# A change to a kernel

A Trainium2 kernel in Tile for eight cores. Each change is traced through the code before it is run; then its result is given, and at the end why.

## The inputs

From the reference program:

~~~python
D_MODEL = 1024
BATCH = 1
SEQ = 512
DEPTH = 1
HEAD_DIM = 64
N_HEADS_SB = 8
N_HEADS_MB = 8
D_SB = N_HEADS_SB * HEAD_DIM
D_MB = N_HEADS_MB * HEAD_DIM
D_MIX = D_SB + D_MB
D_PLE = 256
SB_QBLOCK = 128
MOBA_BLOCK = 256
MOBA_TOPK = 3
MOBA_QCHUNK = 16
RMS_EPS = 1e-6
kernel_name = "hybrid_stickbreak_moba_layer"
_first_inputs = setup_float32
_narrow_inputs = setup_float32
_drawn_inputs = setup_float32
def setup_float32(seed: int = 0) -> dict:
    key = jax.random.key(0)
    ks = jax.random.split(key, 11)
    f32 = jnp.float32
    x = jax.random.normal(ks[0], (BATCH, SEQ, D_MODEL), f32)
    p = jax.random.normal(ks[1], (DEPTH, BATCH, SEQ, D_PLE), f32)
    w_in = jax.random.normal(ks[2], (DEPTH, D_MODEL, 4 * D_MIX), f32) * D_MODEL ** -0.5
    g_mix = 1.0 + 0.02 * jax.random.normal(ks[3], (DEPTH, D_MODEL), f32)
    g_out_sb = 1.0 + 0.02 * jax.random.normal(ks[4], (DEPTH, D_SB), f32)
    g_out_mb = 1.0 + 0.02 * jax.random.normal(ks[5], (DEPTH, D_MB), f32)
    w_out = jax.random.normal(ks[6], (DEPTH, D_MIX, D_MODEL), f32) * D_MIX ** -0.5
    w_ple = jax.random.normal(ks[7], (DEPTH, D_PLE, D_MODEL), f32) * D_PLE ** -0.5
    g_ple = 1.0 + 0.02 * jax.random.normal(ks[8], (DEPTH, D_MODEL), f32)
    w_ple_gate = jax.random.normal(ks[9], (DEPTH, D_MODEL, D_MODEL), f32) * D_MODEL ** -0.5
    g_final = 1.0 + 0.02 * jax.random.normal(ks[10], (D_MODEL,), f32)
    return {"x": x, "p": p, "w_in": w_in, "g_mix": g_mix, "g_out_sb": g_out_sb,
            "g_out_mb": g_out_mb, "w_out": w_out, "w_ple": w_ple, "g_ple": g_ple,
            "w_ple_gate": w_ple_gate, "g_final": g_final}
def setup_float32(seed=0):
    import zlib
    import numpy as np
    out = dict(_first_inputs(seed))
    spreads = {}
    factors = {'g_mix': 3.78, 'g_out_sb': 8.0, 'g_out_mb': 8.0, 'g_ple': 8.0, 'g_final': 2.927}
    for name, (base, spread) in spreads.items():
        noise = np.random.default_rng([zlib.crc32(name.encode()), seed]).standard_normal(out[name].shape)
        drawn = base * np.exp(spread * noise) if base else spread * noise
        out[name] = jnp.asarray(drawn.astype(out[name].dtype))
    for name, factor in factors.items():
        out[name] = (out[name] * factor).astype(out[name].dtype)
    return out
def setup_float32(seed=0):
    out = dict(_narrow_inputs(seed))
    wider = {'g_out_sb': 4.62, 'g_out_mb': 4.48, 'g_ple': 12.0, 'g_final': 3.29}
    for name, times in wider.items():
        mean = out[name].mean()
        out[name] = (mean + times * (out[name] - mean)).astype(out[name].dtype)
    return out
def setup_float32(seed=0):
    import zlib
    import numpy as np
    out = dict(_drawn_inputs(seed))
    spreads = {}
    factors = {}
    for name, (base, spread) in spreads.items():
        noise = np.random.default_rng([zlib.crc32(name.encode()), seed]).standard_normal(out[name].shape)
        drawn = base * np.exp(spread * noise) if base else spread * noise
        out[name] = jnp.asarray(drawn.astype(out[name].dtype))
    for name, factor in factors.items():
        out[name] = (out[name] * factor).astype(out[name].dtype)
    return out
def setup_inputs():
    return {k: jnp.asarray(v).astype(jnp.bfloat16) for k, v in setup_float32(0).items()}
~~~

## The kernel

This version passes the check below.

~~~python
import ml_dtypes
import numpy as np
from concourse import bass, mybir
from concourse.dve_ops import TENSOR_TENSOR_REDUCE_ADD_MAX
BF = mybir.dt.bfloat16
F32 = mybir.dt.float32
ACT = mybir.ActivationFunctionType
ALU = mybir.AluOpType
NEG = -1.0e30
EPS = 1e-6
GROUPS = [list(range(8))]
def input_shard_spec():
    return {"p": (None, None, ("core_a", "core_b", "hbm"), None)}
def _const_table():
    a = np.arange(128)
    ident = (a[:, None] == a[None, :]).astype(np.float32)
    ntri = np.where(a[:, None] >= a[None, :], -1.0, 0.0)
    mask_s = np.where(a[None, :] > a[:, None], 0.0, NEG)
    mask_m = np.where(a[None, :] >= a[:, None], 0.0, NEG)
    mask_q = np.where(a[None, :] <= a[:, None], 0.0, NEG)
    blk = np.stack([a < 64, a >= 64], 1).astype(np.float32)
    return np.concatenate([ident, ntri, mask_s, mask_m, mask_q, blk], 1).astype(ml_dtypes.bfloat16)
def _pair_table():
    a = np.arange(128)
    return (a[:, None] % 64 == a[None, :] % 64).astype(np.float32)
def _slope_table():
    a = np.arange(128)
    out = np.zeros((8, 128, 8), np.float32)
    for h in range(8):
        s = 2.0 ** -(h + 1)
        for jt in range(4):
            out[h, :, jt] = s * (128 * jt + a)
        out[h, :, 4] = s
    return out
def kernel(tc, ins, outs):
    nc = tc.nc
    x, p, w_in = ins["x"][0], ins["p"][0, 0], ins["w_in"][0]
    g_mix, g_sb, g_mb = ins["g_mix"], ins["g_out_sb"], ins["g_out_mb"]
    w_out, w_ple, g_ple = ins["w_out"][0], ins["w_ple"][0], ins["g_ple"]
    w_gate, g_final, out = ins["w_ple_gate"][0], ins["g_final"], outs[0][0]
    ctab = nc.inline_tensor(_const_table(), name="ctab")
    ptab = nc.inline_tensor(_pair_table(), name="ptab")
    stab = nc.inline_tensor(_slope_table(), name="stab")
    with tc.sbuf_pool(name="sb", bufs=1) as sb, tc.psum_pool(name="pp", bufs=8) as pp:
        def bank(dt=F32):
            return pp.tile([128, 512 if dt == F32 else 1024], dt, name="ps", tag="ps")
        nc.scalar.preload_act_table_set("natural_log_exp_and_others")
        grows = sb.tile([17, 128], BF, name="grows")
        nc.scalar.dma_start(out=grows[0:8, :], in_=g_mix[0].rearrange("(k p) -> k p", p=128))
        xt = sb.tile([128, 4, 1024], BF, name="xt")
        for t in range(4):
            nc.sync.dma_start(out=xt[:, t, :], in_=x[bass.ts(t, 128), :])
        con = sb.tile([128, 642], BF, name="con")
        nc.scalar.dma_start(out=con[:], in_=ctab[:, :])
        ident, ntri = con[:, 0:128], con[:, 128:256]
        mask_m, mask_q, blk = con[:, 384:512], con[:, 512:640], con[:, 640:642]
        pid = nc.sync.partition_id()
        wv = w_in.rearrange("(k p) (g c) -> p k g c", p=128, g=8)
        wt = sb.tile([128, 4, 8, 2, 64], BF, name="wt")
        for n in range(4):
            for half in range(2):
                nc.sync.dma_start(
                    out=wt[:, n, :, half, :],
                    in_=wv[:, :, n + 4 * half, bass.ds(pid * 64, 64)],
                )
        pida = nc.scalar.partition_id()
        slope = sb.tile([128, 8], F32, name="slope")
        nc.scalar.dma_start(out=slope[:], in_=stab[bass.ds(pida, 1), :, :].rearrange("o p c -> (o p) c"))
        nc.scalar.dma_start(out=grows[8:16, :], in_=g_ple[0].rearrange("(k p) -> k p", p=128))
        nc.scalar.dma_start(out=grows[16:17, 0:64], in_=g_sb[:, bass.ds(pida * 64, 64)])
        nc.scalar.dma_start(out=grows[16:17, 64:128], in_=g_mb[:, bass.ds(pida * 64, 64)])
        ones = sb.tile([128, 128], BF, name="ones")
        nc.gpsimd.memset(ones[:], 1.0)
        nones = sb.tile([128, 128], BF, name="nones")
        nc.gpsimd.memset(nones[:], -1.0)
        idb = sb.tile([128, 128], BF, name="idb")
        nc.gpsimd.affine_select(out=idb[:], in_=ones[:], pattern=[[-1, 128]], compare_op=ALU.is_equal,
                                fill=0.0, base=0, channel_multiplier=1)
        one32 = sb.tile([1, 1], F32, name="one32")
        nc.gpsimd.memset(one32[:], 1.0)
        epst = sb.tile([128, 1], F32, name="epst")
        nc.gpsimd.memset(epst[:], EPS)
        half_neg = sb.tile([128, 2], F32, name="half_neg")
        nc.gpsimd.memset(half_neg[:], -0.5)
        mask_s = sb.tile([128, 512], BF, name="mask_s")
        nc.gpsimd.memset(mask_s[:], 0.0)
        nc.gpsimd.tensor_copy(mask_s[:, 0:128], con[:, 256:384])
        ks = sb.tile([128, 512], BF, name="ks")
        km = sb.tile([128, 512], BF, name="km")
        nc.gpsimd.memset(ks[64:128, :], 0.0)
        nc.gpsimd.memset(km[0:64, :], 0.0)
        vs = sb.tile([128, 4, 128], BF, name="vs")
        vm = sb.tile([128, 4, 128], BF, name="vm")
        nc.gpsimd.memset(vs[:], 0.0)
        nc.gpsimd.memset(vm[:], 0.0)
        kidx = sb.tile([128, 512], F32, name="kidx")
        nc.gpsimd.iota(kidx[:], [[1, 512]], base=0, channel_multiplier=0, allow_small_or_imprecise_dtypes=True)
        alib = sb.tile([128, 512], F32, name="alib")
        nc.gpsimd.tensor_scalar(alib[:], kidx[:], slope[:, 4:5], None, op0=ALU.mult)
        bias1 = []
        for t in range(4):
            bt = sb.tile([128, 128 * (t + 1)], F32, name=f"bias1_{t}")
            if t:
                nc.gpsimd.tensor_copy(bt[:, 0:128 * t], alib[:, 0:128 * t])
            nc.gpsimd.tensor_add(bt[:, 128 * t:], alib[:, bass.ts(t, 128)], mask_q)
            bias1.append(bt)
        xres = sb.tile([128, 512], BF, name="xres")
        prow = sb.tile([64, 256], BF, name="prow")
        wo = sb.tile([128, 8, 1024], BF, name="wo")
        wple = sb.tile([128, 2, 1024], BF, name="wple")
        wg = sb.tile([128, 8, 1024], BF, name="wg")
        gf = sb.tile([128, 512], BF, name="gf")
        pair = sb.tile([128, 128], F32, name="pair")
        nc.sync.dma_start(out=prow[:], in_=p)
        nc.sync.dma_start(out=wple[:], in_=w_ple.rearrange("(k p) n -> p k n", p=128))
        for h in range(2):
            for r4 in range(2):
                nc.sync.dma_start(
                    out=wo[64 * h:64 * h + 64, 4 * r4:4 * r4 + 4, :],
                    in_=w_out[512 * h + 256 * r4:512 * h + 256 * r4 + 256, :].rearrange("(r p) n -> p r n", p=64))
        for h in range(2):
            nc.sync.dma_start(out=xres[64 * h:64 * h + 64, :],
                              in_=x[bass.ds(pid * 64, 64), 512 * h:512 * h + 512])
        nc.sync.dma_start(out=pair[:], in_=ptab[:, :])
        for q in range(4):
            nc.sync.dma_start(out=wg[:, 2 * q:2 * q + 2, :],
                              in_=w_gate[256 * q:256 * q + 256, :].rearrange("(k p) n -> p k n", p=128))
        for h in range(2):
            nc.sync.dma_start(out=gf[64 * h:64 * h + 64, :],
                              in_=g_final[512 * h:512 * h + 512].unsqueeze(0).to_broadcast([64, 512]))
        gps = bank(BF)
        gcol = sb.tile([128, 17], F32, name="gcol")
        nc.tensor.transpose(gps[:, 0:8], grows[0:8, :], idb[0:8, 0:8])
        nc.vector.tensor_copy(gcol[:, 0:8], gps[:, 0:8])
        xg = sb.tile([128, 8, 512], BF, name="xg")
        sq = sb.tile([128, 8, 512], BF, name="sq")
        ssb = bank()
        for t in range(4):
            tp = bank(BF)
            for k in range(8):
                nc.tensor.transpose(tp[:, bass.ts(k, 128)], xt[:, t, bass.ts(k, 128)], idb[:])
            tp3 = tp[:].rearrange("p (k s) -> p k s", k=8)
            nc.vector.tensor_mul(xg[:, :, bass.ts(t, 128)], tp3,
                                 gcol[:, 0:8].unsqueeze(2).to_broadcast([128, 8, 128]))
            nc.scalar.activation(sq[:, :, bass.ts(t, 128)], tp3, ACT.Square)
            for k in range(8):
                nc.tensor.matmul(ssb[:, bass.ts(t, 128)], ones[:], sq[:, k, bass.ts(t, 128)],
                                 start=(k == 0), stop=(k == 7))
        lnm = sb.tile([128, 512], F32, name="lnm")
        rsb = sb.tile([128, 512], F32, name="rsb")
        nc.scalar.activation(lnm[:], ssb[:], ACT.Ln, bias=epst[:], scale=1.0 / 1024)
        nc.scalar.activation(rsb[:], lnm[:], ACT.Exp, scale=-0.5)
        def proj_t(n):
            ps = bank()
            for k in range(8):
                nc.tensor.matmul(ps[:], wt[:, n, k].rearrange("p a b -> p (a b)"), xg[:, k, :],
                                 start=(k == 0), stop=(k == 7))
            return ps
        qps = proj_t(0)
        qt = sb.tile([128, 512], BF, name="qt")
        nc.vector.scalar_tensor_tensor(qt[:], qps[:], 0.125, rsb[:], op0=ALU.mult, op1=ALU.mult)
        kps = proj_t(1)
        nc.vector.tensor_mul(ks[0:64, :], kps[0:64, :], rsb[0:64, :])
        nc.vector.tensor_mul(km[64:128, :], kps[64:128, :], rsb[64:128, :])
        zt, sp = [None] * 4, [None] * 4
        for jt in (3, 2, 1, 0):
            n = 512 - 128 * jt
            zp = bank()
            nc.tensor.matmul(zp[:, 0:n], ks[:, bass.ts(jt, 128)], qt[:, 128 * jt:], start=True, stop=True)
            zt[jt] = sb.tile([128, n], BF, name=f"zt{jt}")
            nc.vector.tensor_add(zt[jt][:], zp[:, 0:n], mask_s[:, 0:n])
            sp[jt] = sb.tile([128, n], BF, name=f"sp{jt}")
            nc.scalar.activation(sp[jt][:], zt[jt][:], ACT.Softplus)
        mrow = sb.tile([128, 4], F32, name="mrow")
        dm = sb.tile([128, 4, 128], BF, name="dm")
        for t in (3, 2, 1, 0):
            n = 128 * (t + 1)
            s1 = bank()
            nc.tensor.matmul(s1[:, 0:n], qt[:, bass.ts(t, 128)], km[:, 0:n], start=True, stop=True)
            junk = sb.tile([128, n], BF, name=f"junk{t}")
            nc.vector.custom_op(TENSOR_TENSOR_REDUCE_ADD_MAX, out=junk[:], in0=s1[:, 0:n], in1=bias1[t][:],
                                s0=-3.0e38, s1=1.0, accum_out=mrow[:, t:t + 1])
            nc.vector.tensor_scalar(dm[:, t, :], idb[:], mrow[:, t:t + 1], None, op0=ALU.mult)
        rcp = bank()
        rcol = sb.tile([128, 4], F32, name="rcol")
        for t in range(4):
            nc.tensor.transpose(rcp[:, t:t + 1], rsb[0:1, bass.ts(t, 128)], one32[:])
        nc.vector.tensor_copy(rcol[:], rcp[:, 0:4])
        vps = bank()
        for t in range(4):
            for k in range(8):
                nc.tensor.matmul(vps[:, bass.ts(t, 128)], xg[:, k, bass.ts(t, 128)],
                                 wt[:, 2, k].rearrange("p a b -> p (a b)"), start=(k == 0), stop=(k == 7))
        v4 = vps[:].rearrange("p (t c) -> p t c", t=4)
        rc4 = rcol[:].unsqueeze(2).to_broadcast([128, 4, 64])
        nc.vector.tensor_mul(vs[:, :, 0:64], v4[:, :, 0:64], rc4)
        nc.vector.tensor_mul(vm[:, :, 64:128], v4[:, :, 64:128], rc4)
        zps = proj_t(3)
        zr = sb.tile([128, 512], F32, name="zr")
        nc.vector.tensor_mul(zr[:], zps[:], rsb[:])
        pt = [None] * 4
        omb = bank()
        for jt in (0, 1, 2, 3):
            n = 512 - 128 * jt
            s2 = bank()
            nc.tensor.matmul(s2[:, 0:n], km[:, bass.ts(jt, 128)], qt[:, 128 * jt:], start=True, stop=False)
            nc.tensor.matmul(s2[:, 0:n], nones[:], dm[:, jt:, :].rearrange("p t c -> p (t c)"), start=False, stop=False)
            nc.tensor.matmul(s2[:, 0:128], ident, mask_m, start=False, stop=True)
            pt[jt] = sb.tile([128, n], BF, name=f"pt{jt}")
            nc.scalar.activation(pt[jt][:], s2[:, 0:n], ACT.Exp, bias=slope[:, jt:jt + 1])
            nc.tensor.matmul(omb[:, 128 * jt:], vm[:, jt, :], pt[jt][:], start=(jt == 0), stop=(jt == 3))
        lps = bank()
        for t in range(4):
            for jt in range(t + 1):
                nc.tensor.matmul(lps[:, t:t + 1], pt[jt][:, 128 * (t - jt):128 * (t - jt) + 128], ones[:, 0:1],
                                 start=(jt == 0), stop=(jt == t))
        rl = sb.tile([128, 4], F32, name="rl")
        nc.vector.reciprocal(rl[:], lps[:, 0:4])
        drl = sb.tile([128, 4, 128], BF, name="drl")
        for t in range(4):
            nc.vector.tensor_scalar(drl[:, t, :], idb[:], rl[:, t:t + 1], None, op0=ALU.mult)
        rlb = bank()
        nc.tensor.matmul(rlb[:], ones[:], drl[:].rearrange("p t c -> p (t c)"), start=True, stop=True)
        rls = sb.tile([128, 512], F32, name="rls")
        nc.vector.tensor_copy(rls[64:128, :], rlb[64:128, :])
        on = sb.tile([128, 512], F32, name="on")
        osq = sb.tile([128, 512], BF, name="osq")
        nc.vector.tensor_mul(on[64:128, :], omb[64:128, :], rls[64:128, :])
        nc.scalar.activation(osq[64:128, :], on[64:128, :], ACT.Square)
        wts = [None] * 4
        osb = bank()
        for jt in (3, 2, 1, 0):
            n = 512 - 128 * jt
            e = bank()
            nc.tensor.matmul(e[:, 0:n], ident, zt[jt][:], start=True, stop=False)
            nc.tensor.matmul(e[:, 0:n], ntri, sp[jt][:], start=False, stop=(jt == 3))
            for lt in range(jt + 1, 4):
                nc.tensor.matmul(e[:, 128 * (lt - jt):n], nones[:], sp[lt][:], start=False, stop=(lt == 3))
            wts[jt] = sb.tile([128, n], BF, name=f"wts{jt}")
            nc.scalar.activation(wts[jt][:], e[:, 0:n], ACT.Exp)
        for jt in (0, 1, 2, 3):
            nc.tensor.matmul(osb[:, 128 * jt:], vs[:, jt, :], wts[jt][:], start=(jt == 0), stop=(jt == 3))
        th = sb.tile([128, 512], F32, name="th")
        nc.scalar.activation(th[:], zr[:], ACT.Tanh, scale=0.5)
        u = sb.tile([128, 512], F32, name="u")
        nc.vector.scalar_tensor_tensor(u[:], th[:], 1.0, zr[:], op0=ALU.add, op1=ALU.mult)
        nc.tensor.transpose(gps[:, 32:41], grows[8:17, :], idb[8:17, 8:17]) if False else None
        gps2 = bank(BF)
        nc.tensor.transpose(gps2[:, 0:17], grows[:], idb[0:17, 0:17])
        nc.vector.tensor_copy(gcol[:, 8:16], gps2[:, 8:16])
        nc.vector.tensor_scalar(gcol[:, 16:17], gps2[:, 16:17], 0.5, None, op0=ALU.mult)
        mine = sb.tile([128, 8, 34], F32, name="mine")
        every = sb.tile([128, 8, 34], F32, name="every")
        mt = mine[:, :, 0:32].bitcast(BF)
        et = every[:, :, 0:32].bitcast(BF)
        def c8(ap):
            return ap.rearrange("p (s i) -> p s i", s=8)
        gh = gcol[:, 16:17]
        nc.vector.scalar_tensor_tensor(mt[64:128], c8(on[64:128, :]), gh[64:128], c8(u[64:128, :]),
                                       op0=ALU.mult, op1=ALU.mult)
        nc.vector.scalar_tensor_tensor(mt[0:64], c8(osb[0:64, :]), gh[0:64], c8(u[0:64, :]),
                                       op0=ALU.mult, op1=ALU.mult)
        nc.scalar.activation(osq[0:64, :], osb[0:64, :], ACT.Square)
        ssp = bank()
        for c in range(8):
            for h in range(2):
                nc.tensor.matmul(ssp[64 * h:64 * h + 64, 2 * c:2 * c + 2], osq[:, bass.ts(c, 64)], blk,
                                 start=True, stop=True)
        nc.vector.tensor_copy(mine[:, :, 32:34], ssp[:, 0:16].rearrange("p (s i) -> p s i", s=8))
        with tc.collective(replica_groups=GROUPS, shared_outs=[every[:]], sems=1) as cc:
            (recv,) = cc.sems
            inc = cc.remote_dma_broadcast_einops(every[:], mine[:], remote_sem=recv, rearrange="R p S f -> S p R f")
            cc.wait_inc(recv, inc, acquire=[every[:]])
        ptp = bank(BF)
        ptr = sb.tile([128, 2, 64], BF, name="ptr")
        for kk in range(2):
            nc.tensor.transpose(ptp[:, bass.ts(kk, 64)], prow[:, bass.ts(kk, 128)], idb[0:64, 0:64])
        nc.vector.tensor_copy(ptr[:], ptp[:, 0:128].rearrange("p (k i) -> p k i", k=2))
        pwp = bank()
        for kk in range(2):
            for h in range(2):
                nc.tensor.matmul(pwp[64 * h:64 * h + 64, :], ptr[:, kk, :], wple[:, kk, bass.ts(h, 512)],
                                 start=(kk == 0), stop=(kk == 1))
        pwh = sb.tile([128, 512], F32, name="pwh")
        nc.vector.tensor_scalar(pwh[:], pwp[:], 0.5, None, op0=ALU.mult)
        ssr = sb.tile([128, 2], F32, name="ssr")
        nc.vector.tensor_reduce(ssr[:], every[:, :, 32:34].rearrange("p r s -> p s r"),
                                axis=mybir.AxisListType.X, op=ALU.add)
        msr = sb.tile([128, 2], F32, name="msr")
        nc.vector.tensor_scalar(msr[:], ssr[:], 1.0 / 512, EPS, op0=ALU.mult, op1=ALU.add)
        rst = sb.tile([128, 2], F32, name="rst")
        nc.gpsimd.tensor_tensor(rst[:], msr[:], half_neg[:], op=ALU.pow)
        acs, acm = bank(), bank()
        for r in range(8):
            for h in range(2):
                for half, acc in ((0, acs), (64, acm)):
                    nc.tensor.matmul(acc[64 * h:64 * h + 64, :], et[half:half + 64, r, :],
                                     wo[half:half + 64, r, bass.ts(h, 512)], start=(r == 0), stop=(r == 7))
        x1a = sb.tile([128, 512], F32, name="x1a")
        x1 = sb.tile([128, 512], BF, name="x1")
        nc.vector.scalar_tensor_tensor(x1a[:], acs[:], rst[:, 0:1], xres[:], op0=ALU.mult, op1=ALU.add)
        nc.vector.scalar_tensor_tensor(x1[:], acm[:], rst[:, 1:2], x1a[:], op0=ALU.mult, op1=ALU.add)
        def row_rstd(src, scale, eps, name):
            jk = sb.tile([128, 512], BF, name=name + "j")
            s_ = sb.tile([128, 1], F32, name=name + "s")
            nc.scalar.activation(jk[:], src[:], ACT.Square, accum_out=s_[:])
            sp_ = bank()
            nc.tensor.matmul(sp_[:, 0:1], pair[:], s_[:], start=True, stop=True)
            m_ = sb.tile([128, 1], F32, name=name + "m")
            nc.vector.tensor_scalar(m_[:], sp_[:, 0:1], scale, eps, op0=ALU.mult, op1=ALU.add)
            r_ = sb.tile([128, 1], F32, name=name + "r")
            nc.gpsimd.tensor_tensor(r_[:], m_[:], half_neg[:, 0:1], op=ALU.pow)
            return r_
        r1h = row_rstd(x1, 4.0 / 1024, 4 * EPS, "n1")
        x1p = bank(BF)
        x1t = sb.tile([128, 4, 2, 64], BF, name="x1t")
        for c in range(4):
            nc.tensor.transpose(x1p[:, bass.ts(c, 128)], x1[:, bass.ts(c, 128)], idb[:])
        gpl = gcol[:, 8:16].rearrange("p (h c) -> p c h", h=2)
        for c in range(4):
            nc.vector.tensor_mul(x1t[:, c], x1p[:, bass.ts(c, 128)].rearrange("p (h i) -> p h i", h=2),
                                 gpl[:, c].unsqueeze(2).to_broadcast([128, 2, 64]))
        gt = bank()
        for n, (c, hk) in enumerate((c, hk) for c in range(4) for hk in range(2)):
            for h in range(2):
                nc.tensor.matmul(gt[64 * h:64 * h + 64, :], x1t[:, c, hk, :], wg[:, 4 * hk + c, bass.ts(h, 512)],
                                 start=(n == 0), stop=(n == 7))
        th2 = sb.tile([128, 512], F32, name="th2")
        nc.scalar.activation(th2[:], gt[:], ACT.Tanh, scale=r1h[:])
        x2a = sb.tile([128, 512], F32, name="x2a")
        x2 = sb.tile([128, 512], F32, name="x2")
        nc.vector.scalar_tensor_tensor(x2a[:], th2[:], 1.0, pwh[:], op0=ALU.add, op1=ALU.mult)
        nc.vector.tensor_add(x2[:], x2a[:], x1[:])
        r2 = row_rstd(x2, 1.0 / 1024, EPS, "n2")
        fin = sb.tile([128, 512], BF, name="fin")
        nc.vector.scalar_tensor_tensor(fin[:], x2[:], r2[:], gf[:], op0=ALU.mult, op1=ALU.mult)
        big = sb.tile([128, 8, 512], BF, name="big")
        with tc.collective(replica_groups=GROUPS, shared_outs=[big[:]], sems=1) as cc:
            (recv,) = cc.sems
            inc = cc.remote_dma_broadcast_einops(big[:], fin[:], remote_sem=recv, repeat="R p f -> S p R f")
            cc.wait_inc(recv, inc, acquire=[big[:]])
        ov = out.rearrange("(r i) (h n) -> h i r n", r=8, h=2)
        nc.sync.dma_start(out=ov[0], in_=big[0:64])
        nc.scalar.dma_start(out=ov[1], in_=big[64:128])
~~~

## The check

Each version is built for the chip and then run in the instruction-level simulator with its race detector on. The run must end, and the outputs must be finite and agree with the reference within bounds. A version can fail by a data race, a semaphore race, a deadlock, NaN or inf, wrong values, a read of memory that it has not written, or a refusal by the build. The simulator fills memory that was never written with NaN and refuses most reads of bytes that still belong to an earlier tile. Tile gives a tile its slot at its first write; tiles of one tag take their slots in the order in which the code first writes them, while other ready work may be reordered; a deadlock over slots is found when the kernel is built.

## Change 1, to the kernel above

~~~diff
--- before.py
+++ after.py
@@ -1,4 +1,3 @@
-import ml_dtypes
 import numpy as np
 from concourse import bass, mybir
 from concourse.dve_ops import TENSOR_TENSOR_REDUCE_ADD_MAX
@@ -11,15 +10,6 @@
 GROUPS = [list(range(8))]
 def input_shard_spec():
     return {"p": (None, None, ("core_a", "core_b", "hbm"), None)}
-def _const_table():
-    a = np.arange(128)
-    ident = (a[:, None] == a[None, :]).astype(np.float32)
-    ntri = np.where(a[:, None] >= a[None, :], -1.0, 0.0)
-    mask_s = np.where(a[None, :] > a[:, None], 0.0, NEG)
-    mask_m = np.where(a[None, :] >= a[:, None], 0.0, NEG)
-    mask_q = np.where(a[None, :] <= a[:, None], 0.0, NEG)
-    blk = np.stack([a < 64, a >= 64], 1).astype(np.float32)
-    return np.concatenate([ident, ntri, mask_s, mask_m, mask_q, blk], 1).astype(ml_dtypes.bfloat16)
 def _pair_table():
     a = np.arange(128)
     return (a[:, None] % 64 == a[None, :] % 64).astype(np.float32)
@@ -38,71 +28,67 @@
     g_mix, g_sb, g_mb = ins["g_mix"], ins["g_out_sb"], ins["g_out_mb"]
     w_out, w_ple, g_ple = ins["w_out"][0], ins["w_ple"][0], ins["g_ple"]
     w_gate, g_final, out = ins["w_ple_gate"][0], ins["g_final"], outs[0][0]
-    ctab = nc.inline_tensor(_const_table(), name="ctab")
     ptab = nc.inline_tensor(_pair_table(), name="ptab")
     stab = nc.inline_tensor(_slope_table(), name="stab")
-    with tc.sbuf_pool(name="sb", bufs=1) as sb, tc.psum_pool(name="pp", bufs=8) as pp:
-        def bank(dt=F32):
-            return pp.tile([128, 512 if dt == F32 else 1024], dt, name="ps", tag="ps")
-        nc.scalar.preload_act_table_set("natural_log_exp_and_others")
+    with tc.sbuf_pool(name="sb", bufs=1) as sb, tc.psum_pool(name="pp", bufs=5) as pp:
+        def bank(dt=F32, tag="ps", bufs=None):
+            return pp.tile([128, 512 if dt == F32 else 1024], dt, name=tag, tag=tag, bufs=bufs)
+        nc.scalar.preload_act_table_set("softplus")
         grows = sb.tile([17, 128], BF, name="grows")
         nc.scalar.dma_start(out=grows[0:8, :], in_=g_mix[0].rearrange("(k p) -> k p", p=128))
         xt = sb.tile([128, 4, 1024], BF, name="xt")
         for t in range(4):
             nc.sync.dma_start(out=xt[:, t, :], in_=x[bass.ts(t, 128), :])
-        con = sb.tile([128, 642], BF, name="con")
-        nc.scalar.dma_start(out=con[:], in_=ctab[:, :])
-        ident, ntri = con[:, 0:128], con[:, 128:256]
-        mask_m, mask_q, blk = con[:, 384:512], con[:, 512:640], con[:, 640:642]
         pid = nc.sync.partition_id()
-        wv = w_in.rearrange("(k p) (g c) -> p k g c", p=128, g=8)
-        wt = sb.tile([128, 4, 8, 2, 64], BF, name="wt")
+        wv = w_in.rearrange("(k p) (h n c) -> p k n h c", p=128, h=2, n=4)
+        wqk = sb.tile([128, 2, 8, 2, 64], BF, name="wqk")
+        wvz = sb.tile([128, 8, 2, 2, 64], BF, name="wvz")
         for n in range(4):
-            for half in range(2):
-                nc.sync.dma_start(
-                    out=wt[:, n, :, half, :],
-                    in_=wv[:, :, n + 4 * half, bass.ds(pid * 64, 64)],
-                )
+            for h in range(2):
+                dst = wqk[:, n, :, h, :] if n < 2 else wvz[:, :, n - 2, h, :]
+                nc.sync.dma_start(out=dst, in_=wv[:, :, n, h, bass.ds(pid * 64, 64)])
         pida = nc.scalar.partition_id()
         slope = sb.tile([128, 8], F32, name="slope")
         nc.scalar.dma_start(out=slope[:], in_=stab[bass.ds(pida, 1), :, :].rearrange("o p c -> (o p) c"))
-        nc.scalar.dma_start(out=grows[8:16, :], in_=g_ple[0].rearrange("(k p) -> k p", p=128))
-        nc.scalar.dma_start(out=grows[16:17, 0:64], in_=g_sb[:, bass.ds(pida * 64, 64)])
-        nc.scalar.dma_start(out=grows[16:17, 64:128], in_=g_mb[:, bass.ds(pida * 64, 64)])
-        ones = sb.tile([128, 128], BF, name="ones")
-        nc.gpsimd.memset(ones[:], 1.0)
-        nones = sb.tile([128, 128], BF, name="nones")
-        nc.gpsimd.memset(nones[:], -1.0)
+        gpl_rows = sb.tile([8, 128], BF, name="gpl_rows")
+        nc.scalar.dma_start(out=gpl_rows[:], in_=g_ple[0].rearrange("(k p) -> k p", p=128))
+        gob = sb.tile([128, 2, 64], BF, name="gob")
+        nc.scalar.dma_start(out=gob[:, 0, :], in_=g_sb[:, bass.ds(pida * 64, 64)].to_broadcast([128, 64]))
+        nc.scalar.dma_start(out=gob[:, 1, :], in_=g_mb[:, bass.ds(pida * 64, 64)].to_broadcast([128, 64]))
+        ones = sb.tile([128, 512], BF, name="ones")
+        nc.vector.memset(ones[:], 1.0)
         idb = sb.tile([128, 128], BF, name="idb")
-        nc.gpsimd.affine_select(out=idb[:], in_=ones[:], pattern=[[-1, 128]], compare_op=ALU.is_equal,
+        nc.gpsimd.affine_select(out=idb[:], in_=ones[:, 0:128], pattern=[[-1, 128]], compare_op=ALU.is_equal,
                                 fill=0.0, base=0, channel_multiplier=1)
-        one32 = sb.tile([1, 1], F32, name="one32")
-        nc.gpsimd.memset(one32[:], 1.0)
-        epst = sb.tile([128, 1], F32, name="epst")
-        nc.gpsimd.memset(epst[:], EPS)
+        ones32 = sb.tile([128, 128], F32, name="ones32")
+        nc.vector.memset(ones32[:], 1.0)
+        idf = sb.tile([128, 128], F32, name="idf")
+        nc.gpsimd.affine_select(out=idf[:], in_=ones32[:], pattern=[[-1, 128]], compare_op=ALU.is_equal,
+                                fill=0.0, base=0, channel_multiplier=1)
         half_neg = sb.tile([128, 2], F32, name="half_neg")
-        nc.gpsimd.memset(half_neg[:], -0.5)
-        mask_s = sb.tile([128, 512], BF, name="mask_s")
-        nc.gpsimd.memset(mask_s[:], 0.0)
-        nc.gpsimd.tensor_copy(mask_s[:, 0:128], con[:, 256:384])
+        nc.vector.memset(half_neg[:], -0.5)
         ks = sb.tile([128, 512], BF, name="ks")
         km = sb.tile([128, 512], BF, name="km")
-        nc.gpsimd.memset(ks[64:128, :], 0.0)
-        nc.gpsimd.memset(km[0:64, :], 0.0)
-        vs = sb.tile([128, 4, 128], BF, name="vs")
-        vm = sb.tile([128, 4, 128], BF, name="vm")
-        nc.gpsimd.memset(vs[:], 0.0)
-        nc.gpsimd.memset(vm[:], 0.0)
+        nc.vector.memset(ks[64:128, :], 0.0)
+        nc.vector.memset(km[0:64, :], 0.0)
+        nones = sb.tile([128, 128], BF, name="nones")
+        nc.vector.memset(nones[:], -1.0)
+        zeros = sb.tile([128, 128], BF, name="zeros")
+        nc.vector.memset(zeros[:], 0.0)
+        mask_s = sb.tile([128, 128], BF, name="mask_s")
+        nc.gpsimd.affine_select(out=mask_s[:], in_=zeros[:], pattern=[[1, 128]], compare_op=ALU.is_gt,
+                                fill=NEG, base=0, channel_multiplier=-1)
+        ntri = sb.tile([128, 128], BF, name="ntri")
+        nc.gpsimd.affine_select(out=ntri[:], in_=nones[:], pattern=[[-1, 128]], compare_op=ALU.is_ge,
+                                fill=0.0, base=0, channel_multiplier=1)
         kidx = sb.tile([128, 512], F32, name="kidx")
         nc.gpsimd.iota(kidx[:], [[1, 512]], base=0, channel_multiplier=0, allow_small_or_imprecise_dtypes=True)
-        alib = sb.tile([128, 512], F32, name="alib")
-        nc.gpsimd.tensor_scalar(alib[:], kidx[:], slope[:, 4:5], None, op0=ALU.mult)
         bias1 = []
         for t in range(4):
             bt = sb.tile([128, 128 * (t + 1)], F32, name=f"bias1_{t}")
-            if t:
-                nc.gpsimd.tensor_copy(bt[:, 0:128 * t], alib[:, 0:128 * t])
-            nc.gpsimd.tensor_add(bt[:, 128 * t:], alib[:, bass.ts(t, 128)], mask_q)
+            nc.gpsimd.tensor_scalar(bt[:], kidx[:, 0:128 * (t + 1)], slope[:, 4:5], None, op0=ALU.mult)
+            nc.gpsimd.affine_select(out=bt[:, 128 * t:], in_=bt[:, 128 * t:], pattern=[[-1, 128]],
+                                    compare_op=ALU.is_ge, fill=NEG, base=0, channel_multiplier=1)
             bias1.append(bt)
         xres = sb.tile([128, 512], BF, name="xres")
         prow = sb.tile([64, 256], BF, name="prow")
@@ -111,6 +97,7 @@
         wg = sb.tile([128, 8, 1024], BF, name="wg")
         gf = sb.tile([128, 512], BF, name="gf")
         pair = sb.tile([128, 128], F32, name="pair")
+        nc.sync.dma_start(out=pair[:], in_=ptab[:, :])
         nc.sync.dma_start(out=prow[:], in_=p)
         nc.sync.dma_start(out=wple[:], in_=w_ple.rearrange("(k p) n -> p k n", p=128))
         for h in range(2):
@@ -121,156 +108,120 @@
         for h in range(2):
             nc.sync.dma_start(out=xres[64 * h:64 * h + 64, :],
                               in_=x[bass.ds(pid * 64, 64), 512 * h:512 * h + 512])
-        nc.sync.dma_start(out=pair[:], in_=ptab[:, :])
         for q in range(4):
             nc.sync.dma_start(out=wg[:, 2 * q:2 * q + 2, :],
                               in_=w_gate[256 * q:256 * q + 256, :].rearrange("(k p) n -> p k n", p=128))
         for h in range(2):
             nc.sync.dma_start(out=gf[64 * h:64 * h + 64, :],
                               in_=g_final[512 * h:512 * h + 512].unsqueeze(0).to_broadcast([64, 512]))
+        warm = bank()
+        for _ in range(6):
+            nc.tensor.matmul(warm[:], ones[:, 0:128], ones[:], start=True, stop=True)
         gps = bank(BF)
-        gcol = sb.tile([128, 17], F32, name="gcol")
+        gcol = sb.tile([128, 16], F32, name="gcol")
         nc.tensor.transpose(gps[:, 0:8], grows[0:8, :], idb[0:8, 0:8])
         nc.vector.tensor_copy(gcol[:, 0:8], gps[:, 0:8])
         xg = sb.tile([128, 8, 512], BF, name="xg")
-        sq = sb.tile([128, 8, 512], BF, name="sq")
-        ssb = bank()
+        ms = sb.tile([128, 4], F32, name="ms")
+        rcol = sb.tile([128, 4], F32, name="rcol")
+        mse = sb.tile([128, 4], F32, name="mse")
+        rcolh = sb.tile([128, 4], F32, name="rcolh")
+        dg = sb.tile([128, 4, 128], F32, name="dg")
         for t in range(4):
             tp = bank(BF)
             for k in range(8):
                 nc.tensor.transpose(tp[:, bass.ts(k, 128)], xt[:, t, bass.ts(k, 128)], idb[:])
-            tp3 = tp[:].rearrange("p (k s) -> p k s", k=8)
-            nc.vector.tensor_mul(xg[:, :, bass.ts(t, 128)], tp3,
+            nc.vector.tensor_mul(xg[:, :, bass.ts(t, 128)], tp[:].rearrange("p (k s) -> p k s", k=8),
                                  gcol[:, 0:8].unsqueeze(2).to_broadcast([128, 8, 128]))
-            nc.scalar.activation(sq[:, :, bass.ts(t, 128)], tp3, ACT.Square)
-            for k in range(8):
-                nc.tensor.matmul(ssb[:, bass.ts(t, 128)], ones[:], sq[:, k, bass.ts(t, 128)],
-                                 start=(k == 0), stop=(k == 7))
-        lnm = sb.tile([128, 512], F32, name="lnm")
-        rsb = sb.tile([128, 512], F32, name="rsb")
-        nc.scalar.activation(lnm[:], ssb[:], ACT.Ln, bias=epst[:], scale=1.0 / 1024)
-        nc.scalar.activation(rsb[:], lnm[:], ACT.Exp, scale=-0.5)
-        def proj_t(n):
-            ps = bank()
-            for k in range(8):
-                nc.tensor.matmul(ps[:], wt[:, n, k].rearrange("p a b -> p (a b)"), xg[:, k, :],
-                                 start=(k == 0), stop=(k == 7))
-            return ps
-        qps = proj_t(0)
+            sqj = sb.tile([128, 1024], BF, name="sqj", bufs=2)
+            nc.scalar.activation(sqj[:], xt[:, t, :], ACT.Square, scale=1.0 / 32, accum_out=ms[:, t:t + 1])
+        rsb = bank()
+        qps, kps = bank(), bank()
         qt = sb.tile([128, 512], BF, name="qt")
-        nc.vector.scalar_tensor_tensor(qt[:], qps[:], 0.125, rsb[:], op0=ALU.mult, op1=ALU.mult)
-        kps = proj_t(1)
-        nc.vector.tensor_mul(ks[0:64, :], kps[0:64, :], rsb[0:64, :])
-        nc.vector.tensor_mul(km[64:128, :], kps[64:128, :], rsb[64:128, :])
-        zt, sp = [None] * 4, [None] * 4
-        for jt in (3, 2, 1, 0):
-            n = 512 - 128 * jt
-            zp = bank()
-            nc.tensor.matmul(zp[:, 0:n], ks[:, bass.ts(jt, 128)], qt[:, 128 * jt:], start=True, stop=True)
-            zt[jt] = sb.tile([128, n], BF, name=f"zt{jt}")
-            nc.vector.tensor_add(zt[jt][:], zp[:, 0:n], mask_s[:, 0:n])
-            sp[jt] = sb.tile([128, n], BF, name=f"sp{jt}")
-            nc.scalar.activation(sp[jt][:], zt[jt][:], ACT.Softplus)
+        for b in range(2):
+            hb, cs = bass.ts(b, 2), bass.ts(b, 256)
+            nc.vector.tensor_scalar(mse[:, hb], ms[:, hb], EPS, None, op0=ALU.add)
+            nc.gpsimd.tensor_tensor(rcol[:, hb], mse[:, hb], half_neg[:], op=ALU.pow)
+            for t in (2 * b, 2 * b + 1):
+                nc.vector.tensor_scalar(dg[:, t, :], idf[:], rcol[:, t:t + 1], None, op0=ALU.mult)
+            for n, ps in ((0, qps), (1, kps)):
+                for k in range(8):
+                    nc.tensor.matmul(ps[:, cs], wqk[:, n, k].rearrange("p a b -> p (a b)"), xg[:, k, cs],
+                                     start=(k == 0), stop=(k == 7))
+                if n == 0:
+                    nc.tensor.matmul(rsb[:, cs], ones32[:], dg[:, hb, :].rearrange("p t c -> p (t c)"),
+                                     start=True, stop=True)
+            rss = sb.tile([128, 256], F32, name=f"rss{b}")
+            nc.scalar.copy(rss[:], rsb[:, cs])
+            nc.vector.scalar_tensor_tensor(qt[:, cs], qps[:, cs], 0.125, rss[:], op0=ALU.mult, op1=ALU.mult)
+            nc.vector.tensor_mul(ks[0:64, cs], kps[0:64, cs], rss[0:64, :])
+            nc.vector.tensor_mul(km[64:128, cs], kps[64:128, cs], rss[64:128, :])
+        nc.vector.tensor_scalar(rcolh[:], rcol[:], 0.5, None, op0=ALU.mult)
+        zlay = [[(0, 0, 256), (1, 128, 128)], [(0, 256, 256), (1, 256, 256)], [(2, 256, 256), (3, 384, 128)]]
+        zb, sp, where = [], [], {}
+        for b, regs in enumerate(zlay):
+            zp = bank(tag="z", bufs=3)
+            off = 0
+            for jt, q0, n in regs:
+                diag = q0 == 128 * jt
+                nc.tensor.matmul(zp[:, off:off + n], ks[:, bass.ts(jt, 128)], qt[:, q0:q0 + n],
+                                 start=True, stop=not diag)
+                if diag:
+                    nc.tensor.matmul(zp[:, off:off + 128], idb[:], mask_s[:], start=False, stop=True)
+                for c in range(n // 128):
+                    where[jt, q0 // 128 + c] = (b, off + 128 * c)
+                off += n
+            sp_ = sb.tile([128, off], BF, name=f"sp{b}")
+            nc.scalar.activation(sp_[:], zp[:, 0:off], ACT.Softplus)
+            zb.append(zp)
+            sp.append(sp_)
+        vz = []
+        vv = sb.tile([128, 4, 128], BF, name="vv")
+        for b in range(2):
+            vps = bank()
+            for t in (2 * b, 2 * b + 1):
+                o = 256 * (t % 2)
+                for k in range(8):
+                    nc.tensor.matmul(vps[:, o:o + 256], xg[:, k, bass.ts(t, 128)],
+                                     wvz[:, k].rearrange("p a b c -> p (a b c)"), start=(k == 0), stop=(k == 7))
+                nc.scalar.mul(vv[:, t, :], vps[:, o:o + 128], rcol[:, t:t + 1])
+            vz.append(vps)
         mrow = sb.tile([128, 4], F32, name="mrow")
-        dm = sb.tile([128, 4, 128], BF, name="dm")
-        for t in (3, 2, 1, 0):
+        nrow = sb.tile([128, 4], F32, name="nrow")
+        lrow = sb.tile([128, 4], F32, name="lrow")
+        s1b, pb = [], []
+        for t in range(4):
             n = 128 * (t + 1)
             s1 = bank()
             nc.tensor.matmul(s1[:, 0:n], qt[:, bass.ts(t, 128)], km[:, 0:n], start=True, stop=True)
-            junk = sb.tile([128, n], BF, name=f"junk{t}")
-            nc.vector.custom_op(TENSOR_TENSOR_REDUCE_ADD_MAX, out=junk[:], in0=s1[:, 0:n], in1=bias1[t][:],
+            sbt = sb.tile([128, n], F32, name=f"s1b{t}")
+            nc.vector.custom_op(TENSOR_TENSOR_REDUCE_ADD_MAX, out=sbt[:], in0=s1[:, 0:n], in1=bias1[t][:],
                                 s0=-3.0e38, s1=1.0, accum_out=mrow[:, t:t + 1])
-            nc.vector.tensor_scalar(dm[:, t, :], idb[:], mrow[:, t:t + 1], None, op0=ALU.mult)
-        rcp = bank()
-        rcol = sb.tile([128, 4], F32, name="rcol")
-        for t in range(4):
-            nc.tensor.transpose(rcp[:, t:t + 1], rsb[0:1, bass.ts(t, 128)], one32[:])
-        nc.vector.tensor_copy(rcol[:], rcp[:, 0:4])
-        vps = bank()
-        for t in range(4):
-            for k in range(8):
-                nc.tensor.matmul(vps[:, bass.ts(t, 128)], xg[:, k, bass.ts(t, 128)],
-                                 wt[:, 2, k].rearrange("p a b -> p (a b)"), start=(k == 0), stop=(k == 7))
-        v4 = vps[:].rearrange("p (t c) -> p t c", t=4)
-        rc4 = rcol[:].unsqueeze(2).to_broadcast([128, 4, 64])
-        nc.vector.tensor_mul(vs[:, :, 0:64], v4[:, :, 0:64], rc4)
-        nc.vector.tensor_mul(vm[:, :, 64:128], v4[:, :, 64:128], rc4)
-        zps = proj_t(3)
-        zr = sb.tile([128, 512], F32, name="zr")
-        nc.vector.tensor_mul(zr[:], zps[:], rsb[:])
-        pt = [None] * 4
-        omb = bank()
-        for jt in (0, 1, 2, 3):
-            n = 512 - 128 * jt
-            s2 = bank()
-            nc.tensor.matmul(s2[:, 0:n], km[:, bass.ts(jt, 128)], qt[:, 128 * jt:], start=True, stop=False)
-            nc.tensor.matmul(s2[:, 0:n], nones[:], dm[:, jt:, :].rearrange("p t c -> p (t c)"), start=False, stop=False)
-            nc.tensor.matmul(s2[:, 0:128], ident, mask_m, start=False, stop=True)
-            pt[jt] = sb.tile([128, n], BF, name=f"pt{jt}")
-            nc.scalar.activation(pt[jt][:], s2[:, 0:n], ACT.Exp, bias=slope[:, jt:jt + 1])
-            nc.tensor.matmul(omb[:, 128 * jt:], vm[:, jt, :], pt[jt][:], start=(jt == 0), stop=(jt == 3))
-        lps = bank()
-        for t in range(4):
-            for jt in range(t + 1):
-                nc.tensor.matmul(lps[:, t:t + 1], pt[jt][:, 128 * (t - jt):128 * (t - jt) + 128], ones[:, 0:1],
-                                 start=(jt == 0), stop=(jt == t))
-        rl = sb.tile([128, 4], F32, name="rl")
-        nc.vector.reciprocal(rl[:], lps[:, 0:4])
-        drl = sb.tile([128, 4, 128], BF, name="drl")
-        for t in range(4):
-            nc.vector.tensor_scalar(drl[:, t, :], idb[:], rl[:, t:t + 1], None, op0=ALU.mult)
-        rlb = bank()
-        nc.tensor.matmul(rlb[:], ones[:], drl[:].rearrange("p t c -> p (t c)"), start=True, stop=True)
-        rls = sb.tile([128, 512], F32, name="rls")
-        nc.vector.tensor_copy(rls[64:128, :], rlb[64:128, :])
-        on = sb.tile([128, 512], F32, name="on")
-        osq = sb.tile([128, 512], BF, name="osq")
-        nc.vector.tensor_mul(on[64:128, :], omb[64:128, :], rls[64:128, :])
-        nc.scalar.activation(osq[64:128, :], on[64:128, :], ACT.Square)
-        wts = [None] * 4
-        osb = bank()
-        for jt in (3, 2, 1, 0):
-            n = 512 - 128 * jt
-            e = bank()
-            nc.tensor.matmul(e[:, 0:n], ident, zt[jt][:], start=True, stop=False)
-            nc.tensor.matmul(e[:, 0:n], ntri, sp[jt][:], start=False, stop=(jt == 3))
-            for lt in range(jt + 1, 4):
-                nc.tensor.matmul(e[:, 128 * (lt - jt):n], nones[:], sp[lt][:], start=False, stop=(lt == 3))
-            wts[jt] = sb.tile([128, n], BF, name=f"wts{jt}")
-            nc.scalar.activation(wts[jt][:], e[:, 0:n], ACT.Exp)
-        for jt in (0, 1, 2, 3):
-            nc.tensor.matmul(osb[:, 128 * jt:], vs[:, jt, :], wts[jt][:], start=(jt == 0), stop=(jt == 3))
-        th = sb.tile([128, 512], F32, name="th")
-        nc.scalar.activation(th[:], zr[:], ACT.Tanh, scale=0.5)
-        u = sb.tile([128, 512], F32, name="u")
-        nc.vector.scalar_tensor_tensor(u[:], th[:], 1.0, zr[:], op0=ALU.add, op1=ALU.mult)
-        nc.tensor.transpose(gps[:, 32:41], grows[8:17, :], idb[8:17, 8:17]) if False else None
+            nc.vector.tensor_scalar(nrow[:, t:t + 1], mrow[:, t:t + 1], -1.0, None, op0=ALU.mult)
+            s1b.append(sbt)
+        wsb = []
+        for b, regs in enumerate(zlay):
+            off = 0
+            todo = []
+            for jt, q0, n in regs:
+                todo.append((off, n, ntri, sp[b][:, off:off + n]))
+                for lt in range(jt + 1, 4):
+                    cols = [c for c in range(q0 // 128, q0 // 128 + n // 128) if (lt, c) in where]
+                    if not cols:
+                        continue
+                    sb_i, so = where[lt, cols[0]]
+                    w_ = 128 * len(cols)
+                    todo.append((off + 128 * (cols[0] - q0 // 128), w_, nones, sp[sb_i][:, so:so + w_]))
+                off += n
+            for i, (o, n, lh, rh) in enumerate(todo):
+                nc.tensor.matmul(zb[b][:, o:o + n], lh[:], rh, start=False, stop=(i == len(todo) - 1),
+                                 skip_group_check=True)
+            w_ = sb.tile([128, off], BF, name=f"wsb{b}")
+            nc.scalar.activation(w_[:], zb[b][:, 0:off], ACT.Exp)
+            wsb.append(w_)
         gps2 = bank(BF)
-        nc.tensor.transpose(gps2[:, 0:17], grows[:], idb[0:17, 0:17])
-        nc.vector.tensor_copy(gcol[:, 8:16], gps2[:, 8:16])
-        nc.vector.tensor_scalar(gcol[:, 16:17], gps2[:, 16:17], 0.5, None, op0=ALU.mult)
-        mine = sb.tile([128, 8, 34], F32, name="mine")
-        every = sb.tile([128, 8, 34], F32, name="every")
-        mt = mine[:, :, 0:32].bitcast(BF)
-        et = every[:, :, 0:32].bitcast(BF)
-        def c8(ap):
-            return ap.rearrange("p (s i) -> p s i", s=8)
-        gh = gcol[:, 16:17]
-        nc.vector.scalar_tensor_tensor(mt[64:128], c8(on[64:128, :]), gh[64:128], c8(u[64:128, :]),
-                                       op0=ALU.mult, op1=ALU.mult)
-        nc.vector.scalar_tensor_tensor(mt[0:64], c8(osb[0:64, :]), gh[0:64], c8(u[0:64, :]),
-                                       op0=ALU.mult, op1=ALU.mult)
-        nc.scalar.activation(osq[0:64, :], osb[0:64, :], ACT.Square)
-        ssp = bank()
-        for c in range(8):
-            for h in range(2):
-                nc.tensor.matmul(ssp[64 * h:64 * h + 64, 2 * c:2 * c + 2], osq[:, bass.ts(c, 64)], blk,
-                                 start=True, stop=True)
-        nc.vector.tensor_copy(mine[:, :, 32:34], ssp[:, 0:16].rearrange("p (s i) -> p s i", s=8))
-        with tc.collective(replica_groups=GROUPS, shared_outs=[every[:]], sems=1) as cc:
-            (recv,) = cc.sems
-            inc = cc.remote_dma_broadcast_einops(every[:], mine[:], remote_sem=recv, rearrange="R p S f -> S p R f")
-            cc.wait_inc(recv, inc, acquire=[every[:]])
+        nc.tensor.transpose(gps2[:, 16:24], gpl_rows[:], idb[0:8, 0:8])
+        nc.vector.tensor_copy(gcol[:, 8:16], gps2[:, 16:24])
         ptp = bank(BF)
         ptr = sb.tile([128, 2, 64], BF, name="ptr")
         for kk in range(2):
@@ -283,6 +234,62 @@
                                  start=(kk == 0), stop=(kk == 1))
         pwh = sb.tile([128, 512], F32, name="pwh")
         nc.vector.tensor_scalar(pwh[:], pwp[:], 0.5, None, op0=ALU.mult)
+        rl = sb.tile([128, 4], F32, name="rl")
+        rlr = sb.tile([128, 4], F32, name="rlr")
+        ssrow = sb.tile([128, 4, 2], F32, name="ssrow")
+        mine = sb.tile([128, 8, 34], F32, name="mine")
+        every = sb.tile([128, 8, 34], F32, name="every")
+        mt = mine[:, :, 0:32].bitcast(BF)
+        et = every[:, :, 0:32].bitcast(BF)
+        for t in range(4):
+            n = 128 * (t + 1)
+            col = slice(t, t + 1)
+            pbt = sb.tile([128, n], BF, name=f"pb{t}")
+            nc.scalar.activation(pbt[:], s1b[t][:], ACT.Exp, bias=nrow[:, col], accum_out=lrow[:, col])
+            nc.vector.reciprocal(rl[:, col], lrow[:, col])
+            nc.vector.tensor_mul(rlr[:, col], rl[:, col], rcolh[:, col])
+            pT = bank(BF)
+            for jt in range(t + 1):
+                nc.tensor.transpose(pT[:, bass.ts(jt, 128)], pbt[:, bass.ts(jt, 128)], idb[:])
+            pTs = sb.tile([128, n], BF, name=f"pTs{t}")
+            nc.vector.tensor_copy(pTs[:], pT[:, 0:n])
+            zps = vz[t // 2][:, 256 * (t % 2) + 128:256 * (t % 2) + 256]
+            th = sb.tile([128, 128], F32, name=f"th{t}")
+            nc.scalar.activation(th[:], zps, ACT.Tanh, scale=rcolh[:, col])
+            u = sb.tile([128, 128], F32, name=f"u{t}")
+            nc.vector.scalar_tensor_tensor(u[:], th[:], 1.0, zps, op0=ALU.add, op1=ALU.mult)
+            ug = sb.tile([128, 128], F32, name=f"ug{t}")
+            nc.gpsimd.tensor_mul(ug[:], u[:], gob[:].rearrange("p a b -> p (a b)"))
+            op_ = bank()
+            for jt in range(t + 1):
+                b, o = where[jt, t]
+                nc.tensor.matmul(op_[:, 0:64], wsb[b][:, o:o + 128], vv[:, jt, 0:64], start=(jt == 0), stop=(jt == t))
+            for jt in range(t + 1):
+                nc.tensor.matmul(op_[:, 64:128], pTs[:, bass.ts(jt, 128)], vv[:, jt, 64:128],
+                                 start=(jt == 0), stop=(jt == t))
+            tr = sb.tile([128, 128], BF, name=f"tr{t}")
+            nc.vector.scalar_tensor_tensor(tr[:, 0:64], op_[:, 0:64], rcolh[:, col], ug[:, 0:64],
+                                           op0=ALU.mult, op1=ALU.mult)
+            nc.vector.scalar_tensor_tensor(tr[:, 64:128], op_[:, 64:128], rlr[:, col], ug[:, 64:128],
+                                           op0=ALU.mult, op1=ALU.mult)
+            oj = sb.tile([128, 128], BF, name=f"oj{t}")
+            nc.scalar.activation(oj[:, 0:64], op_[:, 0:64], ACT.Square, accum_out=ssrow[:, t, 0:1])
+            nc.scalar.activation(oj[:, 64:128], op_[:, 64:128], ACT.Square, scale=rl[:, col],
+                                 accum_out=ssrow[:, t, 1:2])
+            tT = bank(BF)
+            nc.tensor.transpose(tT[:, 0:128], tr[:], idb[:])
+            nc.vector.tensor_copy(mt[:, 2 * t:2 * t + 2, :], tT[:, 0:128].rearrange("p (s i) -> p s i", s=2))
+        ssp = bank()
+        ssv = ssrow[:].rearrange("p t s -> p (t s)")
+        for h in range(2):
+            nc.tensor.matmul(ssp[:, 8 * h:8 * h + 8], pair[64 * h:64 * h + 64, :], ssv[64 * h:64 * h + 64, :],
+                             start=True, stop=True)
+        nc.vector.tensor_copy(mine[:, :, 32:34].rearrange("p (t h) s -> p h t s", h=2),
+                              ssp[:, 0:16].rearrange("p (h t s) -> p h t s", h=2, t=4))
+        with tc.collective(replica_groups=GROUPS, shared_outs=[every[:]], sems=1) as cc:
+            (recv,) = cc.sems
+            inc = cc.remote_dma_broadcast_einops(every[:], mine[:], remote_sem=recv, rearrange="R p S f -> S p R f")
+            cc.wait_inc(recv, inc, acquire=[every[:]])
         ssr = sb.tile([128, 2], F32, name="ssr")
         nc.vector.tensor_reduce(ssr[:], every[:, :, 32:34].rearrange("p r s -> p s r"),
                                 axis=mybir.AxisListType.X, op=ALU.add)
~~~

### Trace

1. The diff, hunk by hunk.
- Header: `_const_table` and the `ml_dtypes` import go, and `ctab` and `con` go with them.
- Pools: `pp` has 5 buffers for tag `ps`; tag `z` has `bufs=3`.
- Weights: `wt` becomes `wqk` and `wvz`. `gob` and `gpl_rows` replace rows of `grows`.
- Constants: memsets move to `nc.vector`; `idf`, `mask_s`, `ntri` and `bias1` come from `affine_select`.
- Norm: `ms`, `rcol`, `dg`, `rsb` (PSUM), `rss`, with q and k projected in column halves.
- Stick-breaking: three `z` banks packed by `zlay`, later accumulated into again.
- Values and gate: `vps` pairs, `vv`. MoBA: `s1b`, `pbt`, `pTs`.
- Output loop, then `ssp` from `pair` halves, and the first collective moves after these.

2. Are there enough PSUM banks? The two tags take 5 + 3 = 8 banks, and the chip has 8 per partition. In tag `ps` the order up to the end of the output loop is warm, gps, four `tp`, qps, rsb, kps, vps0, vps1, four `s1`, gps2, ptp, pwp, then `pT`, `op_`, `tT` per trip. Only vps0 and vps1 live long (the `zps` reads); vps0 ends after t=1 and vps1 after t=3. Three slots rotate for the rest, and each of those is released by reads that need no later `ps` tile. Tag `z` has exactly three tiles, each held to its Exp. The slots raise no cycle.

3. Do the weight indices agree? The old `n + 4 * half` over `g=8` equals `(h n c)` with h=2, n=4. `wvz[:, k]` flattens as (v: h, 64), (z: h, 64), so 256 columns; `vps` offset o=0 or 256 holds v at o and z at o+128. `zps` reads `256*(t%2)+128`, which is z. They agree.

4. Are the new constants right? `mask_s` keeps 0 where column − partition > 0 and otherwise fills NEG, as the old table did. `ntri` keeps −1 where partition ≥ column. `bias1` keeps columns ≤ partition in its diagonal block. `idf` is an identity. Each source (`zeros`, `nones`, `ones32`, `kidx`) is written before its read, so no unwritten bytes are met here.

5. Norm. `Square` with `scale=1/32` gives the mean of squares in `ms`; `rcol` is `pow(-0.5)` over `half_neg[128,2]`, matching `hb` of width 2. `rsb` is ones × diagonal, broadcasting rstd along columns. For b=1, `start=True` in `qps[:, 256:512]` clears the bits of the whole bank, but b=0's group has ended and data are not cleared. Columns 0..255 get no further matmul, so nothing is lost.

6. Does the same hold in the `z` banks, where later matmuls do return? Run b=0, regs `(0,0,256),(1,128,128)`.
- jt=0, off=0: `start=True, stop=not diag` writes z to columns 0..255 and sets their bits. diag is true, so the mask is added into 0..127.
- jt=1, off=256: `start=True` writes columns 256..383. By the Trainium skill's PSUM page, such a matmul clears the written bits of its entire 2 KiB bank in the quadrants it writes. The output covers all 128 partitions, so columns 0..255 now have clear bits, their z data still in place. The mask adds into 256..383.
- `Softplus` reads 0..383: the data are intact, so `sp[0]` is right.

7. Now the second accumulation, `start=False` throughout with `skip_group_check=True`. For b=0 the `todo` list is:
- (0, 256, ntri, `sp[0][:,0:256]`): the bits of 0..255 are clear, so it overwrites; z and mask are gone, and the bits become set.
- lt=1: cols among 0,1 with (1,c) in `where` gives c=1, so (128, 128, nones, `sp[0][:,256:384]`) adds.
- lt=2 and lt=3: none.
- (256, 128, ntri, ...): bits set, so it adds onto z, correctly.

Nothing restores the bits in between: ScalarE's read changes none, and no other matmul without a start touches 0..255 before the ntri one.

8. The middle and last banks. b=1: jt=0 at 0..255, then jt=1 at 256..511 with `start=True`; jt=0's z is overwritten. b=2: jt=2 at 0..255 with its mask, then jt=3 at 256..383; jt=2's z and mask are overwritten. So jt=0 and jt=2 hold only exp(−sum of softplus) instead of exp(z − sum). In the diagonal blocks of jt=0 and jt=2 the −1e30 vanishes, and entries that should be 0 are up to 1.

9. Does this reach the output? `wsb` feeds `op_[:, 0:64]` at `where[jt, t]` for every t; t=0 uses only block (0,0), which is wholly wrong and admits future keys. It goes through `tr`, `mt`, the collective and `wo` into `x1`, and the sum of squares is taken of the same wrong values, so normalising cannot undo it. All values are finite: exponents are ≤ 0.

10. MoBA: `s1b` holds score plus bias, Exp with `nrow` gives rows ≤ 1, and `lrow` is positive. `rlr` carries 1/l and half of rstd. `pTs` is copied from transposes; K order matches `vv[:, jt]`. This path is consistent.

11. `ssp`: h=0 uses `pair[0:64]`, h=1 uses `pair[64:128]`, both writing all 128 partitions of one bank, 8 fp32 columns each. The operands start in different row tiles. The skill's PSUM page says that such writes into one bank and quadrant raise a collision on the chip from 4 columns up, and queue order alone does not separate them. Is this caught first? It is a true hazard; whether the race detector models row tiles is not shown. The placement of values is right: h goes to s=2t+h.

12. Weighing. The lost z is certain on every schedule, since same-tile matmuls keep order and the bits follow from the flags. The `ssp` bank conflict comes later in the program and depends on overlap and on the detector. No build refusal, NaN or slot cycle was found. The forecast is a run that ends with finite but wrong values; the bank conflict is the second candidate.

Verdict before the run: it gives wrong values (chance of passing: 5 in 100).

### Result

The version failed with a data race.

~~~text
concourse.bass_interp.WorkerRaceCondition: Worker process crashed during simulation: 1 (exit code 1), 2 (exit code 1), 3 (exit code 1), 4 (exit code 1), 5 (exit code 1), 6 (exit code 1), 7 (exit code 1), 8 (exit code 1)
Worker 1 raised bass_rust.PsumBankConflict: PSUM bank conflict (core 0): PE WRITE(ps_561) and the earlier PE WRITE(ps_561) both use PSUM bank 0, partitions 0-31, and nothing orders them: the earlier instruction is PE instruction #345 and engine PE is only synchronized with PE instructions through #342. PSUM collision: two Tensor Engine matmuls from different row tiles (stationary operands at SBUF partitions 0 and 64, tiling mode 64x128) write the same PSUM bank quadrant (partitions 0-127 and 0-127) without ordering. The PE array runs different row tiles of one tiling mode concurrently; on trn2 [cut]
Prior Instruction I-562 :  PE Matmult wait:S[Activation_88]>=32 out=[dt.float32@ps_561_set:[[512, 128], [1, 8]]] in=[dt.float32@ssrow_436_set:[[8, 64], [1, 8]], dt.float32@pair_181_set:[[128, 64], [1, 128]]] start_tensor_calc=True stop_tensor_calc=True tile_size=(64, 128) tile_position=(0, 0)  layer=timed_kernel
Current Instruction I-563 :  PE Matmult out=[dt.float32@ps_561_set+8:[[512, 128], [1, 8]]] in=[dt.float32@ssrow_436_set+512:[[8, 64], [1, 8]], dt.float32@pair_181_set+8192:[[128, 64], [1, 128]]] start_tensor_calc=True stop_tensor_calc=True tile_size=(64, 128) tile_position=(64, 0)  update:S[PE_88]+=2 layer=timed_kernel
Prior Instruction Traceback:
File "kernel.py", line 285, in kernel
nc.tensor.matmul(ssp[:, 8 * h:8 * h + 8], pair[64 * h:64 * h + 64, :], ssv[64 * h:64 * h + 64, :],
Current Instruction Traceback:
File "kernel.py", lin
~~~

## Trying a fix

Step 11 found it: `ps_561` is `ssp`, #345 is I-562 at row tile 0, I-563 is at 64; the message is cut. Give each row tile its own bank. Steps 6 to 8 found the second fault: every `z` bank needs one start covering all its columns.

~~~diff
--- before.py
+++ after.py
@@ -162,11 +162,14 @@
         for b, regs in enumerate(zlay):
             zp = bank(tag="z", bufs=3)
+            width = sum(r[2] for r in regs)
+            nc.tensor.matmul(zp[:, 0:width], zeros[:], ones[:, 0:width], start=True, stop=False)
             off = 0
             for jt, q0, n in regs:
                 diag = q0 == 128 * jt
+                last = jt == regs[-1][0]
                 nc.tensor.matmul(zp[:, off:off + n], ks[:, bass.ts(jt, 128)], qt[:, q0:q0 + n],
-                                 start=True, stop=not diag)
+                                 start=False, stop=last and not diag)
                 if diag:
-                    nc.tensor.matmul(zp[:, off:off + 128], idb[:], mask_s[:], start=False, stop=True)
+                    nc.tensor.matmul(zp[:, off:off + 128], idb[:], mask_s[:], start=False, stop=last)
                 for c in range(n // 128):
                     where[jt, q0 // 128 + c] = (b, off + 128 * c)
@@ -280,11 +283,11 @@
             nc.tensor.transpose(tT[:, 0:128], tr[:], idb[:])
             nc.vector.tensor_copy(mt[:, 2 * t:2 * t + 2, :], tT[:, 0:128].rearrange("p (s i) -> p s i", s=2))
-        ssp = bank()
         ssv = ssrow[:].rearrange("p t s -> p (t s)")
+        mss = mine[:, :, 32:34].rearrange("p (t h) s -> p h t s", h=2)
         for h in range(2):
-            nc.tensor.matmul(ssp[:, 8 * h:8 * h + 8], pair[64 * h:64 * h + 64, :], ssv[64 * h:64 * h + 64, :],
+            ssp = bank()
+            nc.tensor.matmul(ssp[:, 0:8], pair[64 * h:64 * h + 64, :], ssv[64 * h:64 * h + 64, :],
                              start=True, stop=True)
-        nc.vector.tensor_copy(mine[:, :, 32:34].rearrange("p (t h) s -> p h t s", h=2),
-                              ssp[:, 0:16].rearrange("p (h t s) -> p h t s", h=2, t=4))
+            nc.vector.tensor_copy(mss[:, h], ssp[:, 0:8].rearrange("p (t s) -> p t s", t=4))
         with tc.collective(replica_groups=GROUPS, shared_outs=[every[:]], sems=1) as cc:
             (recv,) = cc.sems
~~~

The two `ssp` tiles lie in different banks, so their row tiles no longer meet; tag `ps` stays at 5 slots, with only short-lived tiles there. In each `z` bank one zero matmul clears and then sets the bits of all 384 or 512 used columns, so scores, masks and the later sums all add. The risks are the group check on the longer group and a tolerance missed by values that no run has compared yet. Chance of passing: 83 in 100.

The patched version passed the check.

The pass confirms the two hunks together; neither was run alone, so the loss of z is not proven by a run, and the patched version was not run on a chip. It cures the bank conflict, at the price of a second `ps` tile and a split copy; the three zero matmuls belong to the `z` hunk. "needs one start covering all its columns" is false: one start on the first matmul of each `z` bank would do, since later regions overwrite where bits are clear.

## Why change 1 failed

The rule that decides the case is in the message and in the Trainium skill's PSUM page: different row tiles of one tiling mode may run at once, and software must order their writes to one bank and quadrant. Disjoint columns do not help, and queue order does not order them.

Before the change, the `ssp` matmuls took `osq[:, bass.ts(c, 64)]` and `blk`, all 128 partitions from partition 0, so one row tile made every write.

For the `z` banks the same page gives the rule: a start clears the written bits of the whole bank in its quadrants, and a later matmul without a start overwrites there. Before the change each `zp` held one group, `zt` kept z in SBUF, and `e` was a new group.

A chip would be at risk too: the page measured error 1004 at 4 or more fp32 columns per matmul, and here there are 8. Not run on a chip.

The trace in hindsight. Step 11 found the conflict and used the PSUM page's threshold, yet left it open with "whether the race detector models row tiles is not shown". Step 12 then ranked it second because it "depends on overlap and on the detector". The stated check counts a race detector, and the two adjacent `ssp` matmuls have no wait between them. An unordered access is refused as the program runs, whereas wrong values are compared only after it ends, so the conflict comes first.

Steps 6 to 9 are sound by the PSUM page's rule on `first_mm`. No run shows the loss by itself: the first stopped before its outputs were compared, and the patched version has both faults mended. Step 2's "released by reads that need no later `ps` tile" is false of `qps`: its read into `qt` takes `rss`, which is copied from `rsb`, a `ps` tile first written after `qps`. With five slots `qps`, `rsb` and `kps` are held at once, so no cycle follows and that step's conclusion stands.

To carry over. When matmuls of one tiling mode take operands that start in different row tiles, check whether they write the same PSUM bank and quadrant, in whatever columns, with nothing but queue order between them; rank that ahead of wrong values, which are compared only after the run ends.
